# A change to a kernel

A Trainium2 kernel in Tile. Each change is traced through the code before it is run; then its result is given, and at the end why.

## The inputs

From the reference program:

~~~python
D_MODEL = 1024
BATCH = 1
SEQ = 2048
DEPTH = 1
CHUNK = 64
MIX_WIDTH = D_MODEL
POOL_WIDTH = MIX_WIDTH // 2
POOL_WINDOWS = (2, 4, 8, 16)
POOL_GROUPS = len(POOL_WINDOWS)
POOL_GROUP_DIM = POOL_WIDTH // POOL_GROUPS
DN_WIDTH = MIX_WIDTH - POOL_WIDTH
DN_HEADS = 4
DN_HEAD_DIM = DN_WIDTH // DN_HEADS
CONV_K = 4
IN_COLS = POOL_WIDTH + 4 * DN_WIDTH + 2 * DN_HEADS
MEM_LEN = 256
XA_HEADS = 4
XA_HEAD_DIM = D_MODEL // XA_HEADS
D_FF = 4 * D_MODEL
EPS = 1e-6
kernel_name = "hymba_pool_gdn_memxattn_layer"
_drawn_inputs = setup_inputs
def setup_inputs(seed: int = 0) -> dict:
    key = jax.random.key(seed)
    ks = jax.random.split(key, 24)
    def nrm(k, shape, scale):
        return jax.random.normal(k, shape, jnp.float32) * scale
    def gain(k, shape):
        return 1.0 + 0.05 * jax.random.normal(k, shape, jnp.float32)
    L = DEPTH
    return {
        "x": nrm(ks[0], (BATCH, SEQ, D_MODEL), 1.0),
        "mem": nrm(ks[1], (BATCH, MEM_LEN, D_MODEL), 1.0),
        "norm_mix_g": gain(ks[2], (L, D_MODEL)),
        "w_in": nrm(ks[3], (L, D_MODEL, IN_COLS), D_MODEL ** -0.5),
        "w_pool": nrm(ks[4], (L, POOL_GROUPS, POOL_GROUP_DIM, POOL_GROUP_DIM), POOL_GROUP_DIM ** -0.5),
        "pool_scale": gain(ks[5], (L, POOL_WIDTH)),
        "conv_w": nrm(ks[6], (L, CONV_K, 3 * DN_WIDTH), CONV_K ** -0.5),
        "a_log": jnp.log(jax.random.uniform(ks[7], (L, DN_HEADS), jnp.float32, 1.0, 16.0)),
        "dt_bias": 0.5 + 0.1 * jax.random.normal(ks[8], (L, DN_HEADS), jnp.float32),
        "dn_out_norm_g": gain(ks[9], (L, DN_HEAD_DIM)),
        "w_out": nrm(ks[10], (L, MIX_WIDTH, D_MODEL), MIX_WIDTH ** -0.5),
        "norm_xattn_g": gain(ks[11], (L, D_MODEL)),
        "mem_norm_g": gain(ks[12], (L, D_MODEL)),
        "w_xq": nrm(ks[13], (L, D_MODEL, D_MODEL), D_MODEL ** -0.5),
        "w_xk": nrm(ks[14], (L, D_MODEL, D_MODEL), D_MODEL ** -0.5),
        "w_xv": nrm(ks[15], (L, D_MODEL, D_MODEL), D_MODEL ** -0.5),
        "w_xo": nrm(ks[16], (L, D_MODEL, D_MODEL), D_MODEL ** -0.5),
        "norm_mlp_g": gain(ks[17], (L, D_MODEL)),
        "w_up": nrm(ks[18], (L, D_MODEL, D_FF), D_MODEL ** -0.5),
        "w_down": nrm(ks[19], (L, D_FF, D_MODEL), D_FF ** -0.5),
        "final_norm_g": gain(ks[20], (D_MODEL,)),
    }
def setup_inputs(seed=0):
    import zlib
    import numpy as np
    out = dict(_drawn_inputs(seed))
    spreads = {}
    factors = {'dt_bias': 8.0,
     'dn_out_norm_g': 3.243,
     'norm_xattn_g': 8.0,
     'mem_norm_g': 8.0,
     'norm_mlp_g': 6.526}
    for name, (base, spread) in spreads.items():
        noise = np.random.default_rng([zlib.crc32(name.encode()), seed]).standard_normal(out[name].shape)
        drawn = base * np.exp(spread * noise) if base else spread * noise
        out[name] = __import__('jax').numpy.asarray(drawn.astype(out[name].dtype))
    for name, factor in factors.items():
        out[name] = (out[name] * factor).astype(out[name].dtype)
    return out
~~~

## The kernel

This version passes the check below. Parts that the changes do not touch are left out, as marked.

~~~python
from contextlib import ExitStack
import concourse.bass as bass
import concourse.tile as tile
from concourse import bass_utils, mybir
from concourse.masks import make_identity
from concourse._compat import with_exitstack
F32 = mybir.dt.float32
F32R = mybir.dt.float32r
BF16 = mybir.dt.bfloat16
AF = mybir.ActivationFunctionType
ALU = mybir.AluOpType
P = 128
S = 2048
D = 1024
DFF = 4096
MEM = 256
H = 4
TB = 512
NB = S // TB
NT = TB // P
KC = D // P
# ... lines 22 to 24 left out
SW = 1056
G1, K1, K2, Q1, V1, HN, VO, TS, ND, PD = 3, 3, 2, 4, 5, (17, 17, 17, 16), 4, 0, 3, 1
@with_exitstack
def hymba_layer(ctx: ExitStack, tc: tile.TileContext, x, mem, norm_mix_g, w_in, w_pool, pool_scale, conv_w,
                a_log, dt_bias, dn_out_norm_g, w_out, norm_xattn_g, mem_norm_g, w_xq, w_xk, w_xv, w_xo,
# ... lines 30 to 32 left out
    w_in, w_pool, conv_w, w_out = w_in[0], w_pool[0], conv_w[0], w_out[0]
    w_xq, w_xk, w_xv, w_xo, w_up, w_down = w_xq[0], w_xk[0], w_xv[0], w_xo[0], w_up[0], w_down[0]
    const = ctx.enter_context(tc.tile_pool(name="const", bufs=1))
    wp = ctx.enter_context(tc.tile_pool(name="wp", bufs=3))
    sm = ctx.enter_context(tc.tile_pool(name="sm", bufs=2))
    dram = ctx.enter_context(tc.tile_pool(name="dram", bufs=1, space=bass.MemoryType.DRAM))
    ps_acc = ctx.enter_context(tc.tile_pool(name="ps_acc", bufs=4, space=bass.MemoryType.PSUM))
    ps_tr = ctx.enter_context(tc.tile_pool(name="ps_tr", bufs=2, space=bass.MemoryType.PSUM))
    ps_dl = ctx.enter_context(tc.tile_pool(name="ps_dl", bufs=2, space=bass.MemoryType.PSUM))
    yT_d = [dram.tile([D, TB], F32, tag=f"yT_d{i}", name=f"yT_d{i}") for i in range(NB)]
    wop_d = dram.tile([TB, D], F32, tag="wop_d", name="wop_d")
    wqk_d = dram.tile([D, D], F32, tag="wqk_d", name="wqk_d")
    vwo_d = dram.tile([D, D], F32, tag="vwo_d", name="vwo_d")
    kTm_d = dram.tile([D, MEM], F32, tag="kTm_d", name="kTm_d")
    vTm_d = dram.tile([D, MEM], F32, tag="vTm_d", name="vTm_d")
    NS = NB // 2
# ... lines 49 to 54 stand in the diff
        return ps_acc.tile([P, 512], F32, tag="acc", name=nm)
    def tr_tile(nm):
        return ps_tr.tile([P, 512], F32, tag="tr", name=nm)
    def dl_tile(nm):
        return ps_dl.tile([P, 512], F32, tag="dl", name=nm)
    ident = const.tile([P, P], F32, tag="ident", name="ident")
    make_identity(nc, ident)
    ones = const.tile([P, P], F32, tag="ones", name="ones")
# ... lines 63 to 65 left out
    def wsplit(src, a, n, nm):
        raw = wp.tile([P, SW], F32, tag="w32", name=f"ws_{nm}")[:, :a * n]
        nc.sync.dma_start(raw.rearrange("p (a n) -> p a n", a=a), src)
        hi = wp.tile([P, SW], F32R, tag="whi", name=f"wh_{nm}")[:, :a * n]
        lo = wp.tile([P, SW], F32R, tag="wlo", name=f"wl_{nm}")[:, :a * n]
        split_ps(hi, lo, raw)
        return hi.rearrange("p (a n) -> p a n", a=a), lo.rearrange("p (a n) -> p a n", a=a)
    def split_ps(hi, lo, ps, gain=None):
        if gain is None:
            nc.scalar.copy(hi, ps)
            nc.vector.tensor_tensor(lo, ps, hi.bitcast(F32), ALU.subtract)
        else:
            nc.scalar.activation(hi, ps, AF.Copy, scale=gain)
            nc.vector.scalar_tensor_tensor(lo, ps, gain, hi.bitcast(F32), ALU.mult, ALU.subtract)
# ... lines 80 to 83 left out
    def powmh(dst, src, add):
        nc.scalar.activation(dst, src, AF.Copy, bias=add)
        nc.gpsimd.tensor_tensor(dst, dst, mhalf[:, :dst.shape[-1]], ALU.pow)
    def rms_scale(dst, src, nm):
        ss = sm.tile([P, 1], F32, tag="ss", name=f"ss_{nm}", bufs=4)
        nc.scalar.activation(dst, src, AF.Square, scale=1.0 / 32, accum_out=ss)
# ... lines 90 to 94 left out
    hp = hctx.enter_context(tc.tile_pool(name="hp", bufs=8, side="right"))
    rctx = ctx.enter_context(ExitStack())
    xp = rctx.enter_context(tc.tile_pool(name="xp", bufs=4, side="right"))
    cvp = rctx.enter_context(tc.tile_pool(name="cvp", bufs=2, side="right"))
    def quad(w, kh, nh):
        return w[kh * TB:(kh + 1) * TB, nh * TB:(nh + 1) * TB]
    def y_mat(key):
        if key in ("s", "v"):
# ... lines 103 to 150 stand in the diff
        d2 = actx.enter_context(tc.tile_pool(name="d2", bufs=2))
        sma = actx.enter_context(tc.tile_pool(name="sma", bufs=2))
        def transposed_operand(src_tiles, ntok, gain, nm):
            res = []
            per = 512 // ntok
            for d0 in range(0, KC, per):
                hi = hp.tile([P, 512], F32R, tag="hhi", name=f"hhi_{nm}_{d0}")
                lo = hp.tile([P, 512], F32R, tag="hlo", name=f"hlo_{nm}_{d0}")
                for dd in range(per):
                    d = d0 + dd
                    pt = tr_tile(f"ptr_{nm}_{d}")
                    for t, st in enumerate(src_tiles):
                        nc.tensor.transpose(pt[:, t * P:(t + 1) * P], st[:, d * P:(d + 1) * P], ident)
                    sl = slice(dd * ntok, (dd + 1) * ntok)
                    split_ps(hi[:, sl], lo[:, sl], pt[:, :ntok], gain[:, d:d + 1])
                    res.append((hi[:, sl], lo[:, sl]))
            return res
        threads = []
        def step():
            for th in list(threads):
                try:
                    next(th)
                except StopIteration:
                    threads.remove(th)
        def dense(gen):
            for _ in gen:
                step()
# ... lines 178 to 182 left out
        def x_load(b):
            bk = Blk()
            bk.xts = []
            for t in range(NT):
                xt = xp.tile([P, D], F32, tag="xt", name=f"xt_{b}_{t}")
                nc.sync.dma_start(xt, x[b * TB + t * P:b * TB + (t + 1) * P, :])
                jk = d2.tile([P, D], BF16, tag="jk", name=f"jk_{b}_{t}", bufs=1)
                rs = rms_scale(jk, xt, f"x{b}_{t}")
                nc.vector.tensor_scalar_mul(xt, xt, rs)
                bk.xts.append(xt)
# ... lines 193 to 232 left out
        def load_consts():
            vst = dp.tile([P, P], F32, tag="wpl", name="vst", bufs=2)[:VR, :]
            r0 = 0
            for src, n in ((norm_xattn_g, 8), (mem_norm_g, 8), (norm_mlp_g, 8), (pool_scale, 4), (dn_out_norm_g, 1)):
                nc.sync.dma_start(vst[r0:r0 + n, :], src.rearrange("o (k p) -> (o k) p", p=P))
# ... lines 238 to 246 left out
        def proj_tm(b, bk, c0, n, done):
            if b == 0 and n == 264:
                ws = ws0
            else:
                ws = [wsplit(w_in_v[:, 4 * i:4 * i + 4, c0:c0 + n], 4, n, f"in{b}_{c0}_{i}") for i in range(2)]
            for t in range(NT):
                ps = acc_tile(f"ptm{b}_{c0}_{t}")
# ... lines 254 to 259 left out
        def proj_cm(b, bk, c0, done):
            for cc in range(0, 512, 256):
                ws = [wsplit(w_in_v[:, 4 * i:4 * i + 4, c0 + cc:c0 + cc + 256], 4, 256, f"in{b}_{c0 + cc}_{i}")
                      for i in range(2)]
                for c in range(2):
                    ps = acc_tile(f"pcm{b}_{c0 + cc}_{c}")
# ... lines 266 to 273 left out
        def gates(b, bk):
            ba = bk.ba
            bb, aa = ba[:, :, 0:4], ba[:, :, 4:8]
            nc.vector.tensor_tensor(aa, aa, dtb.unsqueeze(1).broadcast_to([P, NT, H]), ALU.add)
            ab = sma.tile([P, NT, 8], F32, tag="ab", name=f"ab_{b}")
            nc.vector.scalar_tensor_tensor(ab, ba, -1.0, ba, ALU.mult, ALU.max)
            nc.scalar.activation(ab, ab, AF.Exp, scale=-1.0)
# ... lines 281 to 287 left out
            nc.vector.tensor_tensor(beta, mnb, den, ALU.mult)
# ... lines 289 to 291 left out
            nc.vector.tensor_tensor(gg, gg, nega.unsqueeze(1).broadcast_to([P, NT, H]), ALU.mult)
            lnb = sma.tile([P, NT, H], F32, tag="lnb", name=f"lnb_{b}")
            nc.vector.scalar_tensor_tensor(lnb, bb, 0.0, ab[:, :, 0:4], ALU.min, ALU.subtract)
            bk.at = at = [dp.tile([P, H, P], F32, tag=f"at{t}", name=f"at{t}_{b}") for t in range(NT)]
            gs = [sma.tile([P, NT, H], F32R, tag=f"gs{i}", name=f"gs{i}_{b}", bufs=1) for i in range(2)]
            nc.scalar.copy(gs[0], gg)
            nc.vector.tensor_tensor(gs[1], gg, gs[0].bitcast(F32), ALU.subtract)
            def masked(t):
                res = []
                for i, tag in enumerate(("gm", "hx")):
                    m_ = d2.tile([P, H, P], F32R, tag=tag, name=f"gm{i}_{b}_{t}")
                    nc.gpsimd.tensor_tensor(m_, inc4, gs[i].bitcast(F32)[:, t, :].unsqueeze(2).broadcast_to([P, H, P]),
                                            ALU.mult)
                    res.append(m_)
                return res
# ... lines 307 to 319 left out
            nc.vector.tensor_tensor(bk.kds, tail, beta, ALU.mult)
            bk.gates = True
            for t in range(NT):
# ... lines 323 to 325 left out
                if t + 2 < NT:
                    ms_.append(masked(t + 2))
# ... lines 328 to 332 left out
        def conv_silu(b, ps, ch, dst):
            raw = cvp.tile([P, 527], F32, tag="raw", name=f"raw_{b}_{ch}")
# ... lines 335 to 389 left out
        def inverse(b, bk):
# ... lines 391 to 403 left out
            for q4 in range(4):
                sl = slice(32 * q4, 32 * q4 + 32)
# ... lines 406 to 420 left out
            for q4 in range(4):
                sl = slice(32 * q4, 32 * q4 + 32)
# ... lines 423 to 426 left out
        def horner(b, bk, ts):
            UT = bk.UT
            for t in ts:
# ... lines 430 to 436 left out
                pv = dl_tile(f"pvt_{b}_{t}")
# ... lines 438 to 524 left out
        def y_tile(b, bk, t):
# ... lines 526 to 532 left out
            nc.gpsimd.tensor_tensor(s2, sq[:, t, :], sq[:, t, :], ALU.mult)
            nc.gpsimd.tensor_tensor(s2, s2, ms, ALU.mult)
            nc.gpsimd.tensor_scalar(s2, s2, 1.0 / P, EPS, ALU.mult, ALU.add)
            nc.gpsimd.tensor_tensor(s2, s2, mhalf[:, :H], ALU.pow)
            nc.gpsimd.tensor_tensor(s2, s2, sq[:, t, :], ALU.mult)
            while bk.nz < NT:
                yield
            nc.gpsimd.tensor_tensor(zt[t], zt[t], s2.unsqueeze(2).broadcast_to([P, H, P]), ALU.mult)
            nc.vector.tensor_tensor(zt[t], zt[t], ov, ALU.mult)
# ... lines 542 to 547 left out
            nc.scalar.activation(yst, py.rearrange("p (h c) -> p h c", h=H), AF.Copy, scale=g_dn)
            nc.scalar.dma_start(yT_d[b][TB:D, t * P:(t + 1) * P].rearrange("(h p) s -> p h s", p=P), yst)
        def pool_group(b, g, ps):
            w = WINDOWS[g]
            raw = cvp.tile([P, 527], F32, tag="raw", name=f"rawu_{b}_{g}")
            nc.gpsimd.tensor_copy(raw[:, 0:15], uhalo[:, g, :])
            nc.scalar.copy(raw[:, 15:527], ps)
            if b < NB - 1:
                nc.gpsimd.tensor_copy(uhalo[:, g, :], raw[:, 512:527])
            cur, sh, off = raw, 1, 0
            while sh < w:
                nxt = cvp.tile([P, 527], F32, tag="cac" if sh in (1, 4) else "sT", name=f"pl_{b}_{g}_{sh}")
                off += sh
                nc.gpsimd.tensor_tensor(nxt[:, off:527], cur[:, off:527], cur[:, off - sh:527 - sh], ALU.add)
                cur, sh = nxt, sh * 2
            po = cvp.tile([P, 527], F32, tag="cac", name=f"po_{b}_{g}")
            nc.vector.scalar_tensor_tensor(po[:, 0:512], cur[:, 15:527], 1.0 / w, raw[:, 15:527],
                                           ALU.mult, ALU.subtract)
            if b == 0:
                nc.vector.tensor_tensor(po[:, 0:w], cur[:, 15:15 + w], invc[:, 0:w], ALU.mult)
                nc.vector.tensor_tensor(po[:, 0:w], po[:, 0:w], raw[:, 15:15 + w], ALU.subtract)
            nc.gpsimd.dma_start(yT_d[b][g * P:(g + 1) * P, :], po[:, 0:512])
        hcnt = [0]
        def ht(nm):
            hcnt[0] ^= 1
            return hp.tile([P, 512], F32, tag="hhi" if hcnt[0] else "hlo", name=nm)
        def w_pool_out():
            def transposed(g):
# ... lines 576 to 580 left out
                nc.scalar.activation(wpT, pwt[:, :P], AF.Copy, scale=g_psc[:, g:g + 1])
# ... lines 582 to 584 left out
            for g in range(4):
# ... lines 586 to 588 left out
                for hf in range(2):
                    wo = ht(f"wo_{g}_{hf}")
                    nc.sync.dma_start(wo, w_out[g * P:(g + 1) * P, hf * 512:(hf + 1) * 512])
                    wn = ht(f"wn_{g}_{hf}")
                    pw = acc_tile(f"pw_{g}_{hf}")
                    nc.tensor.matmul(pw, lhsT=wpT, rhs=wo, start=True, stop=True)
                    nc.scalar.copy(wn, pw)
                    nc.scalar.dma_start(wop_d[g * P:(g + 1) * P, hf * 512:(hf + 1) * 512], wn)
                yield
        def mem_proj(wsrc, dst, nm):
            mts = []
            for t in range(2):
                ss = sma.tile([P, 2], F32, tag="ss2", name=f"ss2_{nm}_{t}")
                halves = []
                for i in range(2):
                    mt = ht(f"mt_{nm}_{t}_{i}")
                    nc.sync.dma_start(mt, mem[t * P:(t + 1) * P, i * 512:(i + 1) * 512])
                    jk = d2.tile([P, 512], BF16, tag="jk", name=f"jkm_{nm}_{t}_{i}", bufs=1)
                    nc.scalar.activation(jk, mt, AF.Square, scale=1.0 / 32, accum_out=ss[:, i:i + 1])
                    halves.append(mt)
                rs = sma.tile([P, 1], F32, tag="rs", name=f"rsm_{nm}_{t}", bufs=4)
                nc.gpsimd.tensor_tensor(rs, ss[:, 0:1], ss[:, 1:2], ALU.add)
                powmh(rs, rs, EPS)
                for mt in halves:
                    nc.vector.tensor_scalar_mul(mt, mt, rs)
                mts.append(halves)
            yield
            mT = []
            for d0 in range(0, KC, 2):
                hi = hp.tile([P, 512], F32R, tag="hhi", name=f"mhi_{nm}_{d0}")
                lo = hp.tile([P, 512], F32R, tag="hlo", name=f"mlo_{nm}_{d0}")
                for dd in range(2):
                    d = d0 + dd
                    pt = tr_tile(f"ptm_{nm}_{d}")
                    for t in range(2):
                        nc.tensor.transpose(pt[:, t * P:(t + 1) * P], mts[t][d // 4][:, d % 4 * P:(d % 4 + 1) * P],
                                            ident)
                    sl = slice(dd * MEM, (dd + 1) * MEM)
                    split_ps(hi[:, sl], lo[:, sl], pt[:, :MEM], g_mem[:, d:d + 1])
                    mT.append((hi[:, sl], lo[:, sl]))
            yield
            wv_ = wsrc.rearrange("(k p) c -> p k c", p=P)
            dv_ = dst.rearrange("(k p) m -> p k m", p=P)
            for cc in range(0, D, 256):
                ws = [wsplit(wv_[:, 4 * i:4 * i + 4, cc:cc + 256], 4, 256, f"{nm}_{cc}_{i}") for i in range(2)]
                og = ht(f"{nm}og_{cc}")
                for c in range(2):
                    ps = acc_tile(f"{nm}ps_{cc}_{c}")
                    for k in range(KC):
                        wh, wl = ws[k // 4]
                        mm3(ps[:, :MEM], wh[:, k % 4, c * P:(c + 1) * P], wl[:, k % 4, c * P:(c + 1) * P],
                            mT[k][0], mT[k][1], k == 0, k == KC - 1)
                    nc.scalar.copy(og[:, c * MEM:(c + 1) * MEM], ps[:, :MEM])
                    yield
                nc.scalar.dma_start(dv_[:, cc // P:cc // P + 2, :], og.rearrange("p (k m) -> p k m", k=2))
        def mem_load(src, nm):
            sv = src.rearrange("(k p) m -> p k m", p=P)
            res = []
            for i in range(4):
                raw = ht(f"{nm}st_{i}")
                nc.sync.dma_start(raw.rearrange("p (k m) -> p k m", k=2), sv[:, 2 * i:2 * i + 2, :])
                hi = hp.tile([P, 512], F32R, tag="hhi", name=f"{nm}hi_{i}")
                lo = hp.tile([P, 512], F32R, tag="hlo", name=f"{nm}lo_{i}")
                split_ps(hi, lo, raw)
                res += [(hi[:, c * MEM:(c + 1) * MEM], lo[:, c * MEM:(c + 1) * MEM]) for c in range(2)]
            return res
        def mem_qk():
# ... lines 656 to 658 left out
            def prep(h):
                qs = []
                for i in range(4):
                    q_ = ht(f"wq_{h}_{i}").rearrange("p (k e) -> p k e", k=2)
                    nc.sync.dma_start(q_, wq_v[:, 2 * i:2 * i + 2, h * 256:(h + 1) * 256])
                    qs.append(q_)
                wqT = []
                for e in range(2):
                    hi = wp.tile([P, SW], F32R, tag="whi", name=f"wqh_{h}_{e}")
                    lo = wp.tile([P, SW], F32R, tag="wlo", name=f"wql_{h}_{e}")
                    for i in range(2):
# ... lines 670 to 673 left out
                        split_ps(hi[:, i * 512:(i + 1) * 512], lo[:, i * 512:(i + 1) * 512], pt)
                    wqT.append((hi, lo))
                return wqT
            for h in range(H):
                wqT = prep(h)
                yield
                for k in range(KC):
                    ps = acc_tile(f"pqk_{h}_{k}")
                    for e in range(2):
                        kh, kl = kTm[2 * h + e]
                        mm3(ps[:, :MEM], wqT[e][0][:, k * P:(k + 1) * P], wqT[e][1][:, k * P:(k + 1) * P],
                            kh, kl, e == 0, e == 1)
                    if k % 2 == 0:
                        og = ht(f"og_{h}_{k}").rearrange("p (k m) -> p k m", k=2)
                    nc.scalar.copy(og[:, k % 2, :], ps[:, :MEM])
                    if k % 2 == 1:
                        nc.scalar.dma_start(wqk_v[:, k - 1:k + 1, h * MEM:(h + 1) * MEM], og)
                    if k % 4 == 3:
                        yield
        def mem_vo():
            vTm = mem_load(vTm_d, "lv")
            for h in range(H):
                ws = [wsplit(w_xo[(2 * h + e) * P:(2 * h + e + 1) * P, :].unsqueeze(1), 1, D, f"xo_{h}_{e}")
                      for e in range(2)]
                for mc in range(2):
                    for hf in range(2):
                        og = ht(f"ov_{h}_{mc}_{hf}")
                        ps = acc_tile(f"pvo_{h}_{mc}_{hf}")
                        for e in range(2):
                            vh, vl = vTm[2 * h + e]
                            mm3(ps, vh[:, mc * P:(mc + 1) * P], vl[:, mc * P:(mc + 1) * P],
                                ws[e][0][:, 0, hf * 512:(hf + 1) * 512], ws[e][1][:, 0, hf * 512:(hf + 1) * 512],
                                e == 0, e == 1)
# ... lines 707 to 718 stand in the diff
            bk.T = set()
            bk.hn = transposed_operand(bk.xts, TB, g_mix, f"x{b}")
            if b == 0:
                load_consts()
            bk.zt = [dp.tile([P, H, P], F32, tag=f"zt{t}", name=f"zt{t}_{b}") for t in range(NT)]
            bk.ba = sma.tile([P, NT, 8], F32, tag="ba", name=f"ba_{b}")
            def z2_done(t, ps, bk=bk):
                nc.scalar.activation(bk.zt[t][:, 2:4, :], ps[:, 0:256].rearrange("p (h c) -> p h c", c=P), AF.Silu)
                nc.vector.tensor_copy(bk.ba[:, t, :], ps[:, 256:264])
            def z1_done(t, ps, bk=bk):
                nc.scalar.activation(bk.zt[t][:, 0:2, :], ps[:, 0:256].rearrange("p (h c) -> p h c", c=P), AF.Silu)
                bk.nz += 1
            dense(proj_tm(b, bk, C_Z + 256, 264, z2_done))
            threads.append(gates(b, bk))
            bk.kT = dp.tile([P, H, TB], F32, tag="kT", name=f"kT_{b}")
# ... lines 734 to 739 stand in the diff
            threads.append(qk(b, bk))
            bk.vv = dp.tile([P, H, NT, P], F32, tag="vv", name=f"vv_{b}")
            dense(proj_cm(b, bk, C_V, lambda h, ps: threads.append(v_head(b, bk, h, ps))))
            threads.append(chain(b, bk))
            dense(proj_cm(b, bk, C_U, lambda g, ps: pool_group(b, g, ps)))
            dense(proj_tm(b, bk, C_Z, 256, z1_done))
            if b + 1 < NB:
                nxt_blk = x_load(b + 1)
            if b == 0:
# ... lines 749 to 759 stand in the diff
        first = {}
        def prep_first():
            for nm in ("sh", "sl", "th", "tl"):
                first[nm] = [winT.tile([P, D], F32R, tag=nm, name=f"{nm}_f{i}") for i in range(2)]
            for c in range(4):
                for src, hi, lo in ((yT_d[0], "sh", "sl"), (wop_d, "th", "tl")):
                    raw = ht(f"rf_{hi}_{c}")
                    nc.sync.dma_start(raw, src[c * P:(c + 1) * P, 0:TB])
                    sl = slice(c % 2 * TB, (c % 2 + 1) * TB)
                    split_ps(first[hi][c // 2][:, sl], first[lo][c // 2][:, sl], raw)
                yield
        pf = prep_first()
        for _ in mem_vo():
            step()
        for _ in range(4):
            next(pf)
            step()
        while threads:
            step()
    hpl = ctx.enter_context(tc.tile_pool(name="hpl", bufs=8, reuse_waits="tile"))
    ap_ = ctx.enter_context(tc.tile_pool(name="ap", bufs=10, reuse_waits="tile"))
    wx = ctx.enter_context(tc.tile_pool(name="wx", bufs=2, reuse_waits="tile"))
    tr = ctx.enter_context(tc.tile_pool(name="tr", bufs=3, reuse_waits="tile"))
# ... lines 783 to 785 left out
    macros = [(kind, sb, 0) for kind in "osv" for sb in range(NS)]
    macros += [(kind, sb, g) for sb in range(NS) for g in range(DFF // D) for kind in "ud"]
    steps = [(mc, j) for mc in macros for j in ORDER]
    mac = {mc: {} for mc in macros}
    wup_v = w_up.rearrange("(k p) c -> p k c", p=P)
    def wtile(pool, tag, nm, dt=F32, **kw):
        return pool.tile([P, D], dt, tag=tag, name=nm, **kw)
    nraw = [0]
    def loads(n):
        mc, j = steps[n]
# ... lines 796 to 802 stand in the diff
                else:
                    src = {"o": yT_d, "s": n1_d, "v": pT_d}[kind]
                    src = src[2 * sb + c0] if kind == "o" else src[sb][:, c0 * TB:(c0 + 1) * TB]
                    src = src[k0:k0 + TB, :].rearrange("(k p) n -> p k n", p=P)
                m[q] = []
                for i in range(2):
                    t_ = wp.tile([P, SW], F32, tag=("w32", "whi", "wlo")[nraw[0] % 3], name=f"x{q}_{nm}_{i}")[:, :D]
                    nraw[0] += 1
                    nc.sync.dma_start(t_.rearrange("p (k f) -> p k f", k=2), src[:, 2 * i:2 * i + 2, :])
                    m[q].append(t_)
        if n == 0:
            return
# ... lines 815 to 821 stand in the diff
                nc.sync.dma_start(t_.rearrange("p (k n) -> p k n", k=2), src.rearrange("(k p) n -> p k n", p=P))
            else:
                nc.sync.dma_start(t_, sums_d[key][{5: 0, 7: 1, 4: 2, 6: 3}[j], i])
            T.append(t_)
    def prep(n):
        mc, j = steps[n]
        kind, sb, g = mc
        m, nm = mac[mc], f"{n}"
        if kind == "d" and j == 1:
            up = mac["u", sb, g]
            m["11"], m["12"], m["21"], m["22"] = up["c11"], up["c21"], up["c12"], up["c22"]
# ... lines 833 to 849 stand in the diff
        elif part == 1:
            m["N"] = [wtile(ap_, "a", f"n_{k}_{i}") if kind == "d" else wtile(wx, "wn", f"n_{k}_{i}") for i in range(2)]
            for i in range(2):
                eng.tensor_tensor(m["N"][i], m["22"][i], m["21"][i], ALU.subtract)
        elif part == 2:
            for i in range(2):
                eng.tensor_tensor(m["11"][i], m["N"][i], m["11"][i], ALU.add)
# ... lines 857 to 862 stand in the diff
        res = [wtile(pool, tag, f"{kind}r{sb}_{t}") for t in range(8)]
        if kind != "s":
            src = x[sb * D:(sb + 1) * D, :] if kind == "o" else h_d[sb]
            for t in range(8):
                nc.sync.dma_start(res[t], src[t * P:(t + 1) * P, :])
        return res
    def open_rows(k):
        if k < len(macros):
            kind, sb, g = macros[k]
            if kind in "osv" or (kind == "d" and g == 0):
                cur[kind, sb] = rows(kind, sb)
    def chains(n):
        mc, j = steps[n]
        kind, sb, g = mc
        m, nm = mac[mc], f"{n}"
        if kind == "d" and g == DFF // D - 1 and j == 1:
            m["gf"] = wtile(wx, "wn", f"gf{sb}")
            nc.sync.dma_start(m["gf"], final_norm_g.partition_broadcast(P))
        S, T = m["S"].pop(j), m["TT"].pop(j)
        alpha = j in (1, 6, 7, 4)
        key = "A" if alpha else "B"
        start, last = j in (1, 2, 5), j in (4, 2, 3)
        if start:
            if alpha:
                m[key] = [acc_tile(f"A{nm}_{t}") for t in range(4)]
            else:
                m[key] = [(tr_tile if t < 2 else dl_tile)(f"B{nm}_{t}") for t in range(4)]
        for t in range(4):
            ps = m[key][t]
            for c in range(4):
                sh, sl = S[c // 2]
                th, tl = T[c // 2]
                a0, b0 = c % 2 * TB + t * P, c % 2 * TB
                for i_, (l_, r_) in enumerate(((sh, th), (sh, tl), (sl, th))):
                    nc.tensor.matmul(ps, lhsT=l_[:, a0:a0 + P], rhs=r_[:, b0:b0 + TB],
                                     start=start and c == 0 and i_ == 0, stop=last and c == 3 and i_ == 2,
                                     skip_group_check=True)
            yield lambda t=t, ps=ps: {"u": evac_up, "s": evac_sc}.get(kind, evac_add)(n, j, t, ps)
    def evac_up(n, j, t, ps):
        m, nm = mac[steps[n][0]], f"{n}"
        q = {1: "c11", 2: "c11", 6: "c12", 7: "c22", 5: "c22", 4: "c21", 3: "c12"}[j]
        if t == 0 and q not in m:
            m[q] = [wtile(ap_, "a", f"{q}_{nm}_{i}") for i in range(2)]
        whole = m[q][t // 2]
        o_ = whole[:, t % 2 * TB:t % 2 * TB + TB]
        if j in (1, 6, 7):
            nc.scalar.copy(o_, ps)
# ... lines 910 to 918 left out
    PLACE = {1: (0, 0), 2: (0, 0), 6: (0, 1), 7: (4, 1), 5: (4, 1), 4: (4, 0), 3: (0, 1)}
    def evac_add(n, j, t, ps):
        (kind, sb, g), _ = steps[n]
        r, c0 = PLACE[j]
        h_ = cur[kind, sb][r + t]
        sl = slice(c0 * TB, c0 * TB + TB)
        nc.vector.tensor_tensor(h_[:, sl], ps, h_[:, sl], ALU.add)
        if kind == "d" and g == DFF // D - 1 and j in (4, 3):
            jk = jp.tile([P, D], BF16, tag="jk", name=f"fj{sb}_{r + t}")
            rs = rms_scale(jk, h_, f"f{sb}_{r + t}")
            nc.vector.scalar_tensor_tensor(h_, h_, rs, mac[kind, sb, g]["gf"], ALU.mult, ALU.mult)
            nc.sync.dma_start(out[sb * D + (r + t) * P:sb * D + (r + t + 1) * P, :], h_)
    def evac_sc(n, j, t, ps):
        (kind, sb, g), _ = steps[n]
        r, c0 = PLACE[j]
        pr = cur[kind, sb][r + t][:, c0 * TB:(c0 + 1) * TB]
        if j in (1, 6, 7):
            nc.scalar.copy(pr, ps)
            return
        src = ps
        if j != 4:
            nc.vector.tensor_tensor(pr, ps, pr, ALU.add)
            src = pr
        sv, pv = [v.rearrange("p (h m) -> p h m", h=2) for v in (src, pr)]
        mx = sm.tile([P, 2], F32, tag="mx", name=f"mx{n}_{t}", bufs=4)
        nc.vector.tensor_reduce(mx, sv, mybir.AxisListType.X, ALU.max)
        nc.vector.tensor_scalar_mul(mx, mx, -0.0625)
        sx = sm.tile([P, 2], F32, tag="sx", name=f"sx{n}_{t}", bufs=4)
        for i in range(2):
            nc.scalar.activation(pv[:, i, :], sv[:, i, :], AF.Exp, bias=mx[:, i:i + 1], scale=0.0625,
# ... lines 949 to 955 stand in the diff
        ss = sm.tile([P, 4], F32, tag="ss4", name=f"ss{kind}{sb}_{half}", bufs=2)
        for t, h_ in enumerate(hs):
            jk = jp.tile([P, D], BF16, tag="jk", name=f"nj{kind}{sb}_{half}_{t}")
            nc.scalar.activation(jk, h_, AF.Square, scale=1.0 / 32, accum_out=ss[:, t:t + 1])
            nc.sync.dma_start(h_d[sb][(4 * half + t) * P:(4 * half + t + 1) * P, :], h_)
            if t == 1:
                yield
        rs = sm.tile([P, 4], F32, tag="rs4", name=f"rs{kind}{sb}_{half}", bufs=2)
        powmh(rs, ss, EPS)
        yield
        for t, h_ in enumerate(hs):
            nc.vector.tensor_scalar_mul(h_, h_, rs[:, t:t + 1])
        yield
    def turned(kind, sb):
        gain = {"o": g_xat, "s": None, "v": g_mlp}[kind]
        for half in (1, 0):
            dst = {"o": n1_d, "s": pT_d, "v": n3_d}[kind][sb][:, half * TB:(half + 1) * TB]
            src = cur[kind, sb][4 * half:4 * half + 4]
            for d0 in range(0, KC, 2):
                pts = []
                for d in (d0, d0 + 1):
                    pt = (tr_tile if d % 2 else dl_tile)(f"pt{kind}{sb}_{half}_{d}")
                    for t in range(4):
                        nc.tensor.transpose(pt[:, t * P:(t + 1) * P], src[t][:, d * P:(d + 1) * P], ident)
                    pts.append((d, pt))
                def out_(pts=pts):
                    for d, pt in pts:
                        nr = prp.tile([P, TB], F32, tag="pw", name=f"nr{kind}{sb}_{half}_{d}")
                        if d % 2 == 0:
                            if gain is None:
                                nc.scalar.copy(nr, pt)
                            else:
                                nc.scalar.activation(nr, pt, AF.Copy, scale=gain[:, d:d + 1])
                        elif gain is None:
                            nc.vector.tensor_copy(nr, pt)
                        else:
                            nc.vector.tensor_scalar_mul(nr, pt, gain[:, d:d + 1])
# ... lines 993 to 1012 stand in the diff
            r_ = held.pop(0)()
            if r_ is not None:
                rests.append(r_)
    rests = []
    def step_fixed(n):
        k, idx = divmod(n, 7)
        mc = macros[k]
        loads(n + 2)
# ... lines 1021 to 1030 stand in the diff
            old, rests[:] = rests[:], []
            if t == 0:
                flush()
                next(pr, None)
                next(pr, None)
                for r_ in old:
                    r_()
                if 0 < k <= NA and idx == 0 and macros[k - 1][0] != "s":
                    next(sq[k - 1, 1])
            else:
                for r_ in old:
                    r_()
                flush()
# ... lines 1044 to 1049 stand in the diff
            if k < NA and mc[0] != "s":
                if idx == 6 and t == 1:
                    sq[k, 1] = squares(mc[0], mc[1], 1)
                    next(sq[k, 1])
                if idx == 6 and t == 2:
                    next(sq[k, 1])
            if 0 < k <= NA and macros[k - 1][0] != "s":
                if idx == 0 and t == 1:
                    sq[k - 1, 0] = squares(*macros[k - 1][:2], 0)
                    next(sq[k - 1, 0])
                if idx == 0 and t == 2:
                    next(sq[k - 1, 0])
                if idx == 1 and t == 0:
                    next(sq[k - 1, 0])
        sum_units(k, idx)
    def step_free(n):
        k, idx = divmod(n, 7)
# ... lines 1067 to 1071 left out
        if idx == 0:
            open_rows(k)
            adds(k, 0)
            adds(k, 1)
        elif idx == 1:
            adds(k, 2)
            adds(k, 3)
        sum_units(k, idx)
# ... lines 1080 to 1084 left out
    m0["S"] = {1: list(zip(first["sh"], first["sl"]))}
    m0["TT"] = {1: list(zip(first["th"], first["tl"]))}
# ... lines 1087 to 1092 left out
    win = [ctx.enter_context(tc.tile_pool(name=f"win{i}", bufs=2, side="right", reuse_waits="tile")) for i in range(2)]
    for _ in prep(1):
        pass
    adds(0, 0)
    adds(0, 1)
    E_ = mybir.EngineType
    with tc.manual_schedule(engines={E_.PE}):
        with tc.manual_schedule(engines={E_.Activation, E_.DVE, E_.Pool}):
            for n in range(1, 7 * (NA + 1)):
# ... lines 1102 to 1105 left out
        for n in range(7 * (NA + 1), len(steps)):
            step_free(n)
_INS = ['x', 'mem', 'norm_mix_g', 'w_in', 'w_pool', 'pool_scale', 'conv_w', 'a_log', 'dt_bias', 'dn_out_norm_g',
        'w_out', 'norm_xattn_g', 'mem_norm_g', 'w_xq', 'w_xk', 'w_xv', 'w_xo', 'norm_mlp_g', 'w_up', 'w_down',
        'final_norm_g']
_OUTS = [((1, S, D), 'float32')]
def kernel(**inputs):
# ... lines 1113 to 1119 left out
    for name in _INS:
        a = _np.ascontiguousarray(inputs[name])
        arrays[f"in_{name}_dram"] = a
        args.append(nc.dram_tensor(f"in_{name}_dram", a.shape, _mybir.dt.from_np(a.dtype), kind="ExternalInput").ap())
    for i, (shape, dtype) in enumerate(_OUTS):
        dt = _mybir.dt.from_np(_np.dtype(dtype))
        args.append(nc.dram_tensor(f"out_{i}_dram", shape, dt, kind="ExternalOutput").ap())
# ... lines 1127 to 1131 left out
~~~

## The check

Each version is built for the chip and then run in the instruction-level simulator with its race detector on. The run must end, and the outputs must be finite and agree with the reference within bounds. A version can fail by a data race, a semaphore race, a deadlock, NaN or inf, wrong values, a read of memory that it has not written, or a refusal by the build. The simulator fills memory that was never written with NaN and refuses most reads of bytes that still belong to an earlier tile. Tile gives a tile its slot at its first write; tiles of one tag take their slots in the order in which the code first writes them, while other ready work may be reordered; a deadlock over slots is found when the kernel is built.

## Change 1, to the kernel above

~~~diff
--- before.py
+++ after.py
@@ -49,6 +49,8 @@
     h_d = [dram.tile([D, D], F32, tag=f"h_d{i}", name=f"h_d{i}") for i in range(NS)]
     n1_d, pT_d, n3_d = [[dram.tile([D, D], F32, tag=f"{nm}{i}", name=f"{nm}{i}") for i in range(NS)]
                         for nm in ("n1_d", "pT_d", "n3_d")]
+    lo_d = {key: dram.tile([7, 2, P, D], F32, tag=f"lo_{key}", name=f"lo_{key}") for key in "osv"}
+    LO = {1: 0, 2: 1, 3: 2, 5: 3, 7: 4, 4: 5, 6: 6}
     sums_d = {key: dram.tile([4, 2, P, D], F32, tag=f"sums_{key}", name=f"sums_{key}")
               for key in ["o", "s", "v"] + [f"n{i}" for i in range(NS)] + [f"w{i}" for i in range(DFF // D)]}
     def acc_tile(nm):
@@ -103,48 +105,49 @@
             return wqk_d if key == "s" else vwo_d
         i = int(key[1])
         return n3_d[i] if key[0] == "n" else w_down[i * D:(i + 1) * D, :]
+    def y_half(key, kh):
+        if key == "o":
+            return wop_d if kh == 0 else w_out[TB:D, :]
+        return y_mat(key)[kh * TB:(kh + 1) * TB, :]
     def y_quad(key, kh, nh):
-        if key == "o":
-            return quad(wop_d, 0, nh) if kh == 0 else quad(w_out, 1, nh)
-        return quad(y_mat(key), kh, nh)
-    def sums(key, alloc):
+        return y_half(key, kh)[:, nh * TB:(nh + 1) * TB]
+    def sums(key, alloc, eng, low=False):
         W = TB // 2
-        src = y_mat(key).rearrange("(b c p) (a n) -> c p b a n", b=2, p=P, a=2)
+        src = [y_half(key, kh).rearrange("(c p) (a n) -> c p a n", p=P, a=2) for kh in range(2)]
         units = [(c, h) for c in range(4) for h in range(2)]
         def fetch(u):
             c, h = units[u]
-            t_ = alloc(f"cb_{key}_{u}").rearrange("p (b a n) -> p b a n", b=2, a=2)
+            t_ = alloc(f"cb_{key}_{u}")
+            v = t_.rearrange("p (b a n) -> p b a n", b=2, a=2)
             for b in range(2):
-                nc.gpsimd.dma_start(t_[:, b], src[c, :, b, :, h * W:(h + 1) * W])
+                nc.gpsimd.dma_start(v[:, b], src[b][c, :, :, h * W:(h + 1) * W])
             return t_
+        def lows(t_, u, i):
+            b_ = alloc(f"cl_{key}_{u}_{i}").bitcast(F32R)
+            split_ps(b_, b_, t_)
+            return b_.bitcast(F32)
         nxt = fetch(0)
         for u, (c, h) in enumerate(units):
             t_ = nxt
             if u + 1 < len(units):
                 nxt = fetch(u + 1)
-            y11, y12, y21, y22 = t_[:, 0, 0], t_[:, 0, 1], t_[:, 1, 0], t_[:, 1, 1]
-            nc.gpsimd.tensor_tensor(y11, y12, y11, ALU.subtract)
-            nc.gpsimd.tensor_tensor(y12, y22, y12, ALU.subtract)
-            nc.gpsimd.tensor_tensor(y22, y22, y11, ALU.subtract)
-            nc.gpsimd.tensor_tensor(y21, y21, y22, ALU.subtract)
             c0 = c % 2 * TB + h * W
-            nc.gpsimd.dma_start(sums_d[key][:, c // 2, :, c0:c0 + W].rearrange("j p n -> p j n"),
-                                t_.rearrange("p b a n -> p (b a) n"))
-            yield
-    def combos(key, alloc, lq):
-        for c in range(4):
-            ys = []
-            for kh, nh in ((0, 0), (0, 1), (1, 0), (1, 1)):
-                y_ = alloc(f"cb_{key}_{c}_{kh}{nh}")
-                lq.dma_start(y_, y_quad(key, kh, nh)[c * P:(c + 1) * P, :])
-                ys.append(y_)
-            y11, y12, y21, y22 = ys
-            nc.gpsimd.tensor_tensor(y11, y12, y11, ALU.subtract)
-            nc.gpsimd.tensor_tensor(y12, y22, y12, ALU.subtract)
-            nc.gpsimd.tensor_tensor(y22, y22, y11, ALU.subtract)
-            nc.gpsimd.tensor_tensor(y21, y21, y22, ALU.subtract)
-            for j, y_ in enumerate(ys):
-                nc.gpsimd.dma_start(sums_d[key][j, c // 2, :, c % 2 * TB:(c % 2 + 1) * TB], y_)
+            def place(dst):
+                return dst[:, c // 2, :, c0:c0 + W].rearrange("j p n -> p j n")
+            v = t_.rearrange("p (j n) -> p j n", j=4)
+            if low:
+                b_ = lows(t_, u, 0).rearrange("p (j n) -> p j n", j=4)
+                nc.gpsimd.dma_start(place(lo_d[key][0:1]), b_[:, 0:1])
+                nc.gpsimd.dma_start(place(lo_d[key][1:3]), b_[:, 2:4])
+            y11, y12, y21, y22 = v[:, 0], v[:, 1], v[:, 2], v[:, 3]
+            eng.tensor_tensor(y11, y12, y11, ALU.subtract)
+            eng.tensor_tensor(y12, y22, y12, ALU.subtract)
+            eng.tensor_tensor(y22, y22, y11, ALU.subtract)
+            eng.tensor_tensor(y21, y21, y22, ALU.subtract)
+            nc.gpsimd.dma_start(place(sums_d[key]), v)
+            if low:
+                b_ = lows(t_, u, 1).rearrange("p (j n) -> p j n", j=4)
+                nc.gpsimd.dma_start(place(lo_d[key][3:7]), b_)
             yield
     with ExitStack() as actx:
         dp = actx.enter_context(tc.tile_pool(name="dp", bufs=1))
@@ -707,12 +710,13 @@
                         nc.scalar.copy(og, ps)
                         nc.scalar.dma_start(vwo_d[(2 * h + mc) * P:(2 * h + mc + 1) * P, hf * 512:(hf + 1) * 512], og)
                     yield
-        def beside(main, side):
-            for _ in main:
-                next(side, None)
-                yield
-            for _ in side:
-                yield
+        def spare(nm):
+            return xp.tile([P, D], F32, tag="xt", name=nm)
+        def side_sums(*gens):
+            for gen in gens:
+                for _ in gen:
+                    yield
+                    yield
         for b in range(NB):
             bk = nxt_blk
             bk.nk = bk.nq = bk.nv = bk.nz = 0
@@ -734,6 +738,12 @@
             bk.kd = dp.tile([P, H, NT, P], F32, tag="kd", name=f"kd_{b}")
             dense(proj_cm(b, bk, C_K, lambda h, ps: threads.append(k_head(b, bk, h, ps))))
             threads.append(inverse(b, bk))
+            if b == 1:
+                threads.append(side_sums(sums("o", spare, nc.vector, True)))
+            elif b == 2:
+                threads.append(side_sums(sums("w0", spare, nc.vector), sums("w1", spare, nc.vector)))
+            elif b == 3:
+                threads.append(side_sums(sums("s", spare, nc.vector, True)))
             bk.qT = dp.tile([P, H, TB], F32, tag="qT", name=f"qT_{b}")
             bk.sq = sma.tile([P, NT, H], F32, tag="sq", name=f"sq_{b}")
             dense(proj_cm(b, bk, C_Q, lambda h, ps: threads.append(q_head(b, bk, h, ps))))
@@ -749,11 +759,11 @@
                 dense(mem_proj(w_xk, kTm_d, "xk"))
                 dense(w_pool_out())
             elif b == 1:
-                dense(beside(mem_proj(w_xv, vTm_d, "xv"), combos("o", ht, nc.sync)))
+                dense(mem_proj(w_xv, vTm_d, "xv"))
             elif b == 2:
                 dense(mem_qk())
             else:
-                while any(th.gi_code.co_name.endswith("_head") for th in threads):
+                while any(th.gi_code.co_name.endswith(("_head", "_sums")) for th in threads):
                     step()
                 rctx.close()
                 winT = rctx.enter_context(tc.tile_pool(name="winT", bufs=2, side="right", reuse_waits="tile"))
@@ -796,7 +806,7 @@
         kind, sb, g = mc
         m, nm = mac[mc], f"{n}"
         if kind != "d" and j in (1, 2):
-            for q in {1: ("11", "21"), 2: ("22", "12")}[j]:
+            for q in {1: ("11", "21"), 2: ("12", "22")}[j]:
                 k0, c0 = (TB if q[1] == "2" else 0), int(q[0]) - 1
                 if kind == "u":
                     src = wup_v[:, k0 // P:k0 // P + 4, g * D + c0 * TB:g * D + (c0 + 1) * TB]
@@ -815,7 +825,10 @@
         key = {"u": f"n{sb}", "d": f"w{g}"}.get(kind, kind)
         T = m.setdefault("T", {})[j] = []
         for i in range(2):
-            t_ = wtile(tr, "tr", f"t_{nm}_{i}")
+            if n == 1 and i == 0:
+                t_ = wp.tile([P, SW], F32, tag="wlo", name=f"t_{nm}_{i}")[:, :D]
+            else:
+                t_ = wtile(tr, "tr", f"t_{nm}_{i}")
             if j in (1, 2, 3):
                 kh, nh = {1: (0, 0), 2: (1, 0), 3: (1, 1)}[j]
                 src = y_quad(key, kh, nh)[i * 2 * P:(i + 1) * 2 * P, :]
@@ -833,17 +846,27 @@
         raw = m[{1: "11", 2: "12", 6: "N", 7: "21", 5: "11", 4: "22", 3: "12"}[j]]
         S, T = m.setdefault("S", {}).setdefault(j, []), m.setdefault("TT", {}).setdefault(j, [])
         w_ = win[(n + 1) % 2]
+        known = kind in "os" or (kind == "v" and sb > 0)
         for i in range(2):
-            for res, src, a, b in ((S, raw[i], "sh", "sl"), (T, m["T"][j][i], "th", "tl")):
-                hi, lo = wtile(w_, a, f"{a}_{nm}_{i}", F32R), wtile(w_, b, f"{b}_{nm}_{i}", F32R)
-                split_ps(hi, lo, src)
-                res.append((hi, lo))
-                yield
+            T.append([wtile(w_, a, f"{a}_{nm}_{i}", F32R) for a in ("th", "tl")])
+            if known:
+                nc.sync.dma_start(T[i][1].bitcast(F32), lo_d[kind][LO[j], i])
+        for i in range(2):
+            S.append([wtile(w_, a, f"{a}_{nm}_{i}", F32R) for a in ("sh", "sl")])
+            split_ps(*S[i], raw[i])
+            yield
+            if known:
+                nc.scalar.copy(T[i][0], m["T"][j][i])
+            else:
+                split_ps(*T[i], m["T"][j][i])
+                if kind == "v":
+                    nc.sync.dma_start(lo_d[kind][LO[j], i], T[i][1].bitcast(F32))
+            yield
     def adds(k, part):
         mc = macros[k]
         kind = mc[0]
         m = mac[mc]
-        eng = nc.vector if kind == "d" else nc.gpsimd
+        eng = nc.vector if kind == "d" or k <= NA else nc.gpsimd
         if part == 0:
             for i in range(2):
                 eng.tensor_tensor(m["21"][i], m["11"][i], m["21"][i], ALU.subtract)
@@ -857,6 +880,7 @@
         else:
             for i in range(2):
                 eng.tensor_tensor(m["12"][i], m["12"][i], m["N"][i], ALU.subtract)
+    NA = 2 * 3
     cur = {}
     def rows(kind, sb):
         pool, tag = (hpl, "h") if sb == 0 or kind == "d" else (ap_, "a")
@@ -949,7 +973,8 @@
                                  accum_out=sx[:, i:i + 1])
         def rest():
             nc.vector.reciprocal(sx, sx)
-            nc.gpsimd.tensor_tensor(pv, pv, sx.unsqueeze(2).broadcast_to([P, 2, MEM]), ALU.mult)
+            nc.scalar.activation(pv[:, 0, :], pv[:, 0, :], AF.Copy, scale=sx[:, 0:1])
+            nc.vector.tensor_scalar_mul(pv[:, 1, :], pv[:, 1, :], sx[:, 1:2])
         return rest
     def squares(kind, sb, half):
         hs = cur[kind, sb][4 * half:4 * half + 4]
@@ -993,20 +1018,18 @@
                         nc.sync.dma_start(dst[d * P:(d + 1) * P, :], nr)
                 yield out_
     plan = {}
-    for k, i, where in (("s", 0, (2, 2, 3, 3, 4, 4, 5, 5)), ("v", 1, (2, 2, 3, 3, 4, 4, 5, 5)), ("w1", 2, (2, 2, 3, 3)),
-                        ("w1", 3, (2, 2, 3, 3)), ("w0", 4, (2, 2, 3, 3, 4, 4, 5, 5)), ("n0", 5, (4, 4, 4, 5, 5, 5, 6, 6)),
-                        ("w2", 7, (2, 2, 3, 3, 4, 4, 5, 5)), ("w3", 9, (2, 2, 3, 3, 4, 4, 5, 5)),
-                        ("n1", 11, (2, 2, 3, 3, 4, 4, 5, 5))):
-        alloc = (lambda nm: wtile(ap_, "a", nm)) if i < 6 else (lambda nm: wtile(wx, "wn", nm))
+    full = (2, 2, 3, 3, 4, 4, 5, 5)
+    for k, i, where in (("v", 1, full), ("n0", 5, (4, 4, 4, 5, 5, 5, 6, 6)), ("w2", 7, full), ("w3", 9, full),
+                        ("n1", 11, full)):
+        alloc = {1: lambda nm: wtile(ap_, "a", nm), 5: lambda nm: wtile(hpl, "h", nm)}.get(i, lambda nm: wtile(wx, "wn", nm))
         for idx in where:
             plan.setdefault((i, idx), []).append((k, alloc))
     gens = {}
     def sum_units(i, idx):
         for k, alloc in plan.get((i, idx), ()):
             if k not in gens:
-                gens[k] = sums(k, alloc)
+                gens[k] = sums(k, alloc, nc.vector if i <= NA else nc.gpsimd)
             next(gens[k])
-    NA = 2 * 3
     held, sq, tu = [], {}, {}
     def flush():
         while held:
@@ -1021,10 +1044,6 @@
         if idx == 5 and k < NA:
             open_rows(k + 1)
         pr = prep(n + 1)
-        if idx == 6 and k < NA:
-            adds(k + 1, 0)
-        if idx < 3:
-            adds(k, idx + 1)
         if 0 < k <= NA and idx == 0:
             tu[k] = turned(*macros[k - 1][:2])
         for t, ev in enumerate(chains(n)):
@@ -1044,6 +1063,12 @@
                 if t == 1:
                     for _ in pr:
                         pass
+                    if idx == 6 and k < NA:
+                        adds(k + 1, 0)
+                    if 0 < idx < 3:
+                        adds(k, idx + 1)
+                if t == 3 and idx == 6 and k < NA:
+                    adds(k + 1, 1)
             if 0 < k <= NA and (idx, t) in ((0, 2), (0, 3), (2, 0), (2, 1), (2, 2), (2, 3), (3, 0), (3, 1)):
                 held.append(next(tu[k]))
             held.append(ev)
~~~

### Trace

1. Hunks in order.
 - `lo_d` holds 7 DRAM low-part slots each for "o", "s" and "v". `LO` maps j to slot.
 - `y_half`, `sums(key, alloc, eng, low)` and `lows` replace `combos`.
 - `spare` takes tag "xt" (pool xp, 4 slots). `side_sums` yields twice per unit, and becomes a thread at b=1, 2 and 3.
 - `beside` goes, and the wait before `rctx.close()` also covers "_sums".
 - `loads` swaps "22","12" to "12","22" and puts the tile of n=1, i=0 in wp "wlo".
 - `prep` allocates T first and loads known lows by DMA.
 - `adds` uses the vector engine up to `NA`, and its four parts move. `rest` splits its multiply over ACT and DVE.
 - The plan loses s, w0, w1; n0 uses hpl "h".

2. Do the low slots match? In `fetch`, `v[:, b]` with "(b a n)" gives blocks 0..3 = (kh,nh) 00, 01, 10, 11. Before the subtractions, `lo_d[key][0:1]` takes block 0 and `lo_d[key][1:3]` takes blocks 2 and 3. `loads` uses `{1: (0, 0), 2: (1, 0), 3: (1, 1)}`, and LO gives 0, 1, 2: block 0, block 2, block 3. After the subtractions, blocks 0..3 go to lo slots 3..6. The sums map is `{5: 0, 7: 1, 4: 2, 6: 3}`, and LO gives 3, 4, 5, 6. All seven agree.

3. Do the columns match? Unit (c,h) goes to `[:, c // 2, :, c0:c0 + W]` with c0 = c%2*512 + h*256. Unit 0 covers columns 0..255 of i=0; unit 3 (c=1,h=1) covers 768..1023; unit 7 (c=3,h=1) covers 768..1023 of i=1. For "o", `y_half` gives wop_d for kh=0 and `w_out[TB:D, :]` for kh=1, each 512 by 1024. Eight units fill both i halves, so no element of the o and s slots stays unwritten.

4. Is `split_ps(b_, b_, t_)` legal in place? ACT writes the rounded copy into b_; DVE then writes t_ − b_ into b_, reading the same elements at the same place. The result is the low part, stored as F32R. In `prep`, `nc.scalar.copy(T[i][0], m["T"][j][i])` rounds the same fp32 value again, so hi and lo belong together. The reload is a DMA to `.bitcast(F32)` from an F32 tensor. The Trainium skill's DMA page says that a float32r destination always casts and a cast needs the GpSimd queue; with both sides float32 this sync DMA is no cast. Whether a builder check objects to fp32r bytes arriving by DMA, the Trainium skill does not say.

5. Can the "xt" slots close a cycle? At b=1 each unit holds t_u, the prefetched t_{u+1} and two cl tiles: four slots. `x_load(2)` then needs four "xt" tiles. If it fell between units, t_{u+1} would hold a slot, xt_3 would wait for it, and its `lows` would need a slot ordered after xt_3: a deadlock. So the step count decides. The thread starts after the C_K dense. C_Q, C_V, C_U and `proj_tm` C_Z follow before `x_load`. Unit u runs at step 2u+1, so unit 7 runs at step 15. `proj_cm` handles four tiles and `proj_tm` four; a yield per tile gives 16 steps. The yield lines are left out (254 to 259, 266 to 273), but any count of at least 15 suffices, and no prefetch follows unit 7. On the printed loop shapes it fits, with one step to spare.

6. At b=2 two keys need 31 steps. After 16, w0 is finished and w1's first `fetch` comes at step 17. Block 3's xt tiles are released by `transposed_operand`, which reads nothing of w1, so a w1 `fetch` behind them only waits. Where w1 has started before `x_load(3)`, its subtractions are in place and need no new slot, so xt_3 can still obtain its slot. `mem_qk` yields 12 times, and the two dense calls of block 3 come before the "s" thread; w1's end is near step 31. No x_load follows at b=3, so leftover overlap is only waiting, with at most two w1 tiles, neither needing another slot.

7. Do sources exist? wop_d is written by `w_pool_out` at b=0, read at b=1. wqk_d is written by `mem_qk` at b=2, read at b=3 by "s". w0 and w1 read an input. `co_name` of the thread is "side_sums", which ends in "_sums", so `rctx.close()` comes after its last unit.

8. wp slots: n=0 loads 11 and 21 as w32, whi, wlo, w32; n=1 loads 12 and 22 as whi, wlo, w32, whi. That is 3 w32, 3 whi, 2 wlo, and t_ makes wlo 3 of 3. Macro 1's first tile (nraw 8, wlo) takes the slot t_ leaves after prep(1). nraw 9 and 10 follow 11, last read by prep of j=5; nraw 11 follows 21. Then 12, 13, 14, 15 need 21_1, a 12 or 22 tile, 12_1 and 22_0, whose last preps run by the step of idx 5. Those releases precede the waiters.

9. Moved adds. At idx 6, t=1, prep of the next macro's j=1 has read 11; `adds(k + 1, 0)` then overwrites 21. `adds(k + 1, 1)` at t=3 reads 22, whose DMA is issued by `loads(n + 2)` at that same step. The old N is last read by part 3 at idx 2, so its two "wn" slots are free. Part 2 at idx 1 changes 11 after j=1 and before j=5; part 3 at idx 2 changes 12 after j=2's prep and before j=3's. For k=0, parts 0 and 1 are still before the loop. The block around `if t == 3` has its head left out (lines 1044 to 1049).

10. "v": sb=0 splits and stores all seven j, two i each, to lo_d["v"]; sb=1 is a later macro and reads the same index. Tile orders those DRAM accesses.

11. n0 in hpl "h": v's sb=0 rows fill 8 slots; `turned` yields its eight pairs at idx 0, 2 and 3 of macro 5, before n0's first unit at idx 4. The next "h" rows are for d, macro 7. The plan keeps eight entries for n0 and v, so `next` does not run out. v at i=1 has 8 row tiles plus 2 of 10 in "a", and needs two.

12. `rest`: scale `sx[:, 0:1]` is a [P,1] operand on ACT, and the tile is SBUF fp32; both halves of pv are scaled once.

13. Weighing: no printed line closes a cycle or misreads a slot. The riskiest new access is "xt" sharing at b=1, closed by unit 7 at step 15 before `x_load`, given a yield per tile; next is the DMA into F32R tiles. The forecast is a pass.

Verdict before the run: it passes the check (chance of passing: 73 in 100).

### Result

The version passed the check. It also gave the right result on a Trainium2 chip.

## Why change 1 passed

A near version deadlocked:

~~~text
DeadlockException: Deadlock detected!
Tile t_1_0_9350 (needed by I-9351, InstDMACopy from kernel.py::835) is waiting for a slot of tag 'w32' of pool 'wp' (bufs=3); all of that tag's slots are held by x11_0_0_9334, x21_0_1_9340, x22_1_0_9346.
Tile t_1_1_9352 (needed by I-9353, InstDMACopy from kernel.py::835) is waiting for a slot of tag 'whi' of pool 'wp' (bufs=3); all of that tag's slots are held by x11_0_1_9336, x12_1_0_9342, x22_1_1_9348.
Tile x21_7_1_9769 (needed by I-9770, InstDMACopy from kernel.py::821) is waiting for a slot of tag 'wlo' of pool 'wp' (bufs=3); all of that tag's slots are held by x11_7_0_9763, x12_1_1_9344, x21_0_0_9338.
[cut]
~~~

From that version to this one:

~~~diff
--- before.py
+++ after.py
@@ -826,6 +826,6 @@
         T = m.setdefault("T", {})[j] = []
         for i in range(2):
-            if n == 1:
-                t_ = wp.tile([P, SW], F32, tag=("w32", "whi")[i], name=f"t_{nm}_{i}")[:, :D]
+            if n == 1 and i == 0:
+                t_ = wp.tile([P, SW], F32, tag="wlo", name=f"t_{nm}_{i}")[:, :D]
             else:
                 t_ = wtile(tr, "tr", f"t_{nm}_{i}")
~~~

The tightest place is pool wp while the second tile pair of macro 0 is loaded. By `nraw[0] % 3`, n=0 takes w32, whi, wlo, w32 and n=1 takes whi, wlo, w32, whi. That fills 3 of 3 slots of "w32" and "whi", and 2 of 3 of "wlo". `tag="wlo"` under `if n == 1 and i == 0` takes the one free slot; i=1 goes to pool tr.

The near version used `("w32", "whi")[i]`. Its message names t_1_0 waiting on "w32", held by x11_0_0, x21_0_1, x22_1_0, and t_1_1 on "whi", held by x11_0_1, x12_1_0, x22_1_1. Those are the three holders counted above. Each stays needed by later steps of macro 0, which come after `prep(1)`, and `prep(1)` needs t_1: a cycle. The message also shows x11_7_0 in the third "wlo" slot and x21_7_1 waiting; in the passing version t_1_0 has that slot until `prep(1)` has read it, and x11_7_0 follows.

The rule, from the code and the message: a tile written early needs a slot whose holders do not depend on it. The near version produced no program, so nothing reached a chip.

The trace in hindsight. Step 8 decided it: "3 w32, 3 whi, 2 wlo, and t_ makes wlo 3 of 3" recounts exactly and agrees with the holders in the message. A remark in step 9 is false. Step 9 says that the block around `if t == 3` has its head left out, but lines 1044 to 1049 stand in the diff, and by its indent the block belongs to the printed `else:` of `if t == 0:`. The placement of the adds that step 9 gives is not affected.

Step 8's release order ("nraw 9 and 10 follow 11") rests on `ORDER`, which is left out; x21_0_1 also holds "w32" and may free first. Step 5's 16 steps against 15 rest on left-out yield lines, as it says. The pass settles that "xt" closes no slot cycle and that DMA into the F32R tiles through `.bitcast(F32)` is accepted; the chip run gave the right result too.

To carry over. When a tile moves into a rotating-tag pool, list the holders of each tag at its first write and check that some slot is free, or is freed by work that does not wait for that tile.
